# A change to a kernel

A Trainium2 kernel in raw Bass. Each change is traced through the code before it is run; then its result is given, and at the end why.

## The inputs

From the reference program:

~~~python
D_MODEL = 1024
BATCH = 1
SEQ = 2048
DEPTH = 1
CHUNK = 64
WINDOW = 128
WIN_CHUNKS = WINDOW // CHUNK
A_HEADS = 8
A_KV_HEADS = 2
A_HEAD_DIM = 64
A_GROUP = A_HEADS // A_KV_HEADS
A_WIDTH = A_HEADS * A_HEAD_DIM
A_KV_WIDTH = A_KV_HEADS * A_HEAD_DIM
B_HEADS = 4
B_KEY_DIM = 64
B_VAL_DIM = 128
B_QK_WIDTH = B_HEADS * B_KEY_DIM
B_WIDTH = B_HEADS * B_VAL_DIM
B_GATE_RANK = 16
B_GATE_NORM = 16.0
N_BRANCHES = 2
RMS_EPS = 1e-6
NEG_INF = -1e30
SPLIT_SIZES = (A_WIDTH, A_KV_WIDTH, A_KV_WIDTH, A_WIDTH,
               B_QK_WIDTH, B_QK_WIDTH, B_WIDTH, B_WIDTH,
               B_GATE_RANK, N_BRANCHES * D_MODEL)
D_IN = (A_WIDTH + 2 * A_KV_WIDTH + A_WIDTH + 2 * B_QK_WIDTH + 2 * B_WIDTH
        + B_GATE_RANK + N_BRANCHES * D_MODEL)
kernel_name = "hybrid_swa_sink_gla_adaln"
_drawn_inputs = setup_inputs
def setup_inputs(seed: int = 0) -> dict:
    key = jax.random.key(seed)
    ks = jax.random.split(key, 14)
    f32 = jnp.float32
    x = jax.random.normal(ks[0], (BATCH, SEQ, D_MODEL), f32)
    c = jax.random.normal(ks[1], (BATCH, D_MODEL), f32)
    ada_w = jax.random.normal(ks[2], (DEPTH, D_MODEL, 3 * D_MODEL), f32) * (0.5 * D_MODEL ** -0.5)
    ada_b = jax.random.normal(ks[3], (DEPTH, 3 * D_MODEL), f32) * 0.02
    norm_g = 1.0 + 0.02 * jax.random.normal(ks[4], (DEPTH, D_MODEL), f32)
    w_in = jax.random.normal(ks[5], (DEPTH, D_MODEL, D_IN), f32) * (D_MODEL ** -0.5)
    w_alpha = jax.random.normal(ks[6], (DEPTH, B_GATE_RANK, B_QK_WIDTH), f32) * (B_GATE_RANK ** -0.5)
    b_alpha = jax.random.normal(ks[7], (DEPTH, B_QK_WIDTH), f32) * 0.1
    sinks = jax.random.normal(ks[8], (DEPTH, A_HEADS), f32) * 0.5
    head_norm_g = 1.0 + 0.02 * jax.random.normal(ks[9], (DEPTH, B_VAL_DIM), f32)
    w_branch_a = jax.random.normal(ks[10], (DEPTH, A_WIDTH, D_MODEL), f32) * (A_WIDTH ** -0.5)
    w_branch_b = jax.random.normal(ks[11], (DEPTH, B_WIDTH, D_MODEL), f32) * (B_WIDTH ** -0.5)
    w_out = jax.random.normal(ks[12], (DEPTH, D_MODEL, D_MODEL), f32) * (D_MODEL ** -0.5)
    final_norm_g = 1.0 + 0.02 * jax.random.normal(ks[13], (D_MODEL,), f32)
    return {"x": x, "c": c, "ada_w": ada_w, "ada_b": ada_b, "norm_g": norm_g,
            "w_in": w_in, "w_alpha": w_alpha, "b_alpha": b_alpha, "sinks": sinks,
            "head_norm_g": head_norm_g, "w_branch_a": w_branch_a, "w_branch_b": w_branch_b,
            "w_out": w_out, "final_norm_g": final_norm_g}
def setup_inputs(seed=0):
    import zlib
    import numpy as np
    out = dict(_drawn_inputs(seed))
    spreads = {}
    factors = {'ada_b': 5.238,
     'norm_g': 8.0,
     'b_alpha': 8.0,
     'sinks': 8.0,
     'head_norm_g': 29.23,
     'final_norm_g': 7.645}
    for name, (base, spread) in spreads.items():
        noise = np.random.default_rng([zlib.crc32(name.encode()), seed]).standard_normal(out[name].shape)
        drawn = base * np.exp(spread * noise) if base else spread * noise
        out[name] = __import__('jax').numpy.asarray(drawn.astype(out[name].dtype))
    for name, factor in factors.items():
        out[name] = (out[name] * factor).astype(out[name].dtype)
    return out
~~~

## The kernel

This version passes the check below. Parts that the changes do not touch are left out, as marked.

~~~python
import numpy as np
import concourse.bass as bass
from concourse import mybir
P = 128
D = 1024
SEQ = 2048
NT = 512
TILES = SEQ // NT
KB_D = D // P
TB = NT // P
CHUNK = 64
A_HEADS, A_GROUP, A_DIM = 8, 4, 64
WIN = 2 * CHUNK
B_HEADS, B_K, B_V = 4, 64, 128
RANK = 16
EPS = 1e-6
MASKED = 1e33
SINK_SCALE = 8.0
RSQRT_MAGIC = 0x5F3759DF
QA, KA, VA, GA, QB, KB, VB, GB, ZA, ZM = 0, 512, 640, 768, 1280, 1536, 1792, 2304, 2816, 2832
PANELS = [
    ("w_in", [(QA, 512)]),
# ... lines 23 to 36 left out
P_QA, P_KVQ, P_GA, P_KZ, P_VB, P_GB = range(6)
P_ZM = (6, 7, 9, 10)
P_BR = (8, 11)
P_OUT = (12, 13)
SLOTS = 4 * len(PANELS)
DUOS = 4 * len(PANELS)
RING = 7
STAGES = 2
WIDTH = [sum(n for _, n in cols) for _, cols in PANELS]
FILLS = SLOTS + 8
MOD_GROUPS = [(0, D), (D, D + 512), (D + 512, 2 * D)]
DVE_BLOCKS = 4
def first_fill(slot):
    return slot + sum(min(max(slot - 4 * p, 0), 4) for p in P_BR)
def build(nc, x, c, ada_w, ada_b, norm_g, w_in, w_alpha, b_alpha, sinks, head_g, w_br_a, w_br_b, w_out,
          final_g, ada_b_row, ident_in, suffix_in, chunks_in, dist_in, out):
    F32, F32R, I32 = mybir.dt.float32, mybir.dt.float32r, mybir.dt.int32
    ACT, ALU, AX = mybir.ActivationFunctionType, mybir.AluOpType, mybir.AxisListType
    KIB = 1024
    cursor = [(nc.sbuf_base + 63) // 64 * 64]
    def place(name, shape, dt=F32, at=None):
        size = 4 * int(np.prod(shape[1:]))
        offset = cursor[0] if at is None else at
        if at is None:
            cursor[0] += (size + 31) // 32 * 32
        return nc.alloc_sbuf_tensor_at(name, shape, dt, offset=offset)
    def region(kib):
        at = cursor[0]
        cursor[0] += kib * KIB
        return at
    r_h, r_y, r_qv, r_hi, r_lo = region(32), region(32), region(16), region(16), region(16)
    h_hi = place("h_hi", [P, KB_D, NT], F32R, at=r_h)
    h_lo = place("h_lo", [P, KB_D, NT], F32R, at=r_h + 16 * KIB)
    y_hi = place("y_hi", [P, 8, NT], F32R, at=r_y)
    y_lo = place("y_lo", [P, 8, NT], F32R, at=r_y + 16 * KIB)
    probs = place("probs", [P, 2, A_GROUP, WIN], at=r_y + 8 * KIB)
    v_win = place("v_win", [P, 2, TB, P], at=r_y + 12 * KIB)
    probsT = place("probsT", [P, 2, A_GROUP, P], at=r_y + 24 * KIB)
    res = place("res", [P, TB, D], at=r_y)
    squares = place("squares", [P, D], at=r_y + 16 * KIB)
    qT = place("qT", [P, 4, NT], at=r_qv)
    vb = place("vb", [P, TB, 512], at=r_qv + 8 * KIB)
    gate_a = place("gate_a", [P, 4, NT], at=r_qv)
    gate_b = place("gate_b", [P, 4, NT], at=r_qv + 8 * KIB)
    xn = place("xn", [P, TB, D], at=r_qv)
    ya = place("ya", [P, TB, 512], at=r_hi)
    yb = place("yb", [P, TB, 512], at=r_hi + 8 * KIB)
    m_hi = place("m_hi", [P, KB_D, NT], F32R, at=r_hi)
    qbT = place("qbT", [P, 2, NT], at=r_lo)
    kb = place("kb", [P, TB, 256], at=r_lo + 4 * KIB)
    la = place("la", [P, TB, 256], at=r_lo + 8 * KIB)
    lscr = place("lscr", [P, TB, 256], at=r_lo + 12 * KIB)
    m_lo = place("m_lo", [P, KB_D, NT], F32R, at=r_lo)
    w_hi_at, w_lo_at = region(4 * RING), region(4 * RING)
    w_split_hi = place("w_split_hi", [P, RING, 2, 512], F32R, at=w_hi_at)
    w_split_lo = place("w_split_lo", [P, RING, 2, 512], F32R, at=w_lo_at)
    ss_at = [r_y, r_y + 16 * KIB, w_hi_at + 4 * KIB * (RING - 4), w_lo_at + 4 * KIB * (RING - 4)]
    ada_ss = [place(f"ada_ss{k}", [P, 2 * D], at=ss_at[k // 2] + 8 * KIB * (k % 2)) for k in range(KB_D)]
    ada_gt = [place(f"ada_gt{k}", [P, 2, D], at=r_hi + 8 * KIB * k) for k in range(KB_D // 2)]
    stage = [place(f"stage{i}", [P, 2, 512]) for i in range(STAGES)]
    kT = place("kT", [P, CHUNK + NT])
    vT = place("vT", [P, CHUNK + NT])
    state = place("state", [P, 4, 256])
    dist = place("dist", [P, 2, WIN])
    ident = place("ident", [P, P])
    suffix = place("suffix", [P, P])
    chunks = place("chunks", [P, 2])
    gate_row = place("gate_row", [P, D])
    final_row = place("final_row", [P, D])
    w_al = place("w_al", [RANK + 1, 256])
    zaT = place("zaT", [RANK + 1, NT])
    za = place("za", [P, TB, RANK])
    ones = state[:, 0, 0:P]
    tmp = place("tmp", [P, 2, 512])
    tmp2 = place("tmp2", [P, 2, 512])
    small = place("small", [P, 336])
    h_plain = [tmp2[:, 0, :], tmp2[:, 1, :], tmp[:, 0, :], tmp[:, 1, :]]
    assert cursor[0] <= nc.sbuf_usable_end, cursor[0]
    used = [0]
    def cell(n):
        a = used[0]
        used[0] += n
        return small[:, a:a + n]
    c_col, c_tanh, c_silu = cell(8), cell(8), cell(8)
    shift, gscale, modb, norm_col = cell(8), cell(8), cell(16), cell(8)
    half_g, sink8 = cell(1), cell(8)
    maxs, nmax, esink, sums, rden = (cell(32).rearrange("p (u j) -> p u j", j=4) for _ in range(5))
    decay = cell(16)
    ssq_x, ssq_o, ssq_f = cell(4), cell(16), cell(4)
    rs_x, rs_o, rs_f = cell(4), cell(16), cell(4)
    rs_m, rs_t = cell(16), cell(16)
    assert used[0] <= 336, used
    def psum(name, shape):
        return nc.alloc_psum_tensor(name, shape, F32)
    acc = [psum(f"acc{i}", [P, 512]) for i in range(2)]
    ps_s = psum("ps_s", [P, 4, 256])
    ps_t = psum("ps_t", [P, 2, 512])
    ps_y = psum("ps_y", [P, 512])
    ps_o = psum("ps_o", [P, 512])
    first_banks = [ps_t[:, 0, :], ps_t[:, 1, :], ps_s[:, 0:2, :].rearrange("p a n -> p (a n)"),
                   ps_s[:, 2:4, :].rearrange("p a n -> p (a n)"), ps_y[:], ps_o[:], ps_t[:, 0, :], ps_t[:, 1, :]]
    mod_banks = [(ps_y[:], ps_o[:]), (acc[0][:],), (acc[1][:],)]
    names = """consts_loaded rows_loaded ident_loaded c_loaded stored
        w_ready w_used acc_full
        c_tanh_done silu_ready ss_summed shift_full scale_full shift_ready gt_summed gscale_ready gate_full gate_ready
        x_squared x_scaled xT_full h_hi_ready h_ready
        gate_tanh vT_full v_ready
        scores_full scores_read negmax probs_ready ptrans_full ptrans_read pv_full y_scaled
        zaT_full zaT_ready z_full log_ready la_ready cum_full decay_ready kb_ready kv_full state_ready
        o_full o_squared o_gated yb_ready yT_full yT_hi_ready yT_ready
        m_plain m_hi_ready m_ready res_ready res_squared result_ready
        dve_step act_step pool_step pe_turn pool_turn""".split()
    S = {n: nc.alloc_semaphore(n) for n in names}
    acc_free = [nc.alloc_semaphore(f"acc_free{i}") for i in range(2)]
    xT_read = [nc.alloc_semaphore(f"xT_read{i}") for i in range(2)]
    x_loaded = [nc.alloc_semaphore(f"x_loaded{i}") for i in range(TB)]
    res_loaded = [nc.alloc_semaphore(f"res_loaded{i}") for i in range(TB)]
    ss_loaded = [[nc.alloc_semaphore(f"ss_loaded{n}_{k}") for k in range(KB_D)] for n in range(len(MOD_GROUPS))]
    gt_loaded = [nc.alloc_semaphore(f"gt_loaded{k}") for k in range(KB_D // 2)]
    stage_loaded = [nc.alloc_semaphore(f"stage_loaded{i}") for i in range(STAGES)]
    (consts_loaded, rows_loaded, ident_loaded, c_loaded, stored,
     w_ready, w_used, acc_full,
     c_tanh_done, silu_ready, ss_summed, shift_full, scale_full, shift_ready, gt_summed, gscale_ready, gate_full, gate_ready,
     x_squared, x_scaled, xT_full, h_hi_ready, h_ready,
     gate_tanh, vT_full, v_ready,
     scores_full, scores_read, negmax, probs_ready, ptrans_full, ptrans_read, pv_full, y_scaled,
     zaT_full, zaT_ready, z_full, log_ready, la_ready, cum_full, decay_ready, kb_ready, kv_full, state_ready,
     o_full, o_squared, o_gated, yb_ready, yT_full, yT_hi_ready, yT_ready,
     m_plain, m_hi_ready, m_ready, res_ready, res_squared, result_ready,
     dve_step, act_step, pool_step, pe_turn, pool_turn) = (S[n] for n in names)
    CONSTS = 9
    def may_fill(t, f):
        return t * (FILLS // 2) + (f // 2 + 1)
    def filled(t, f):
        return t * FILLS + (f + 1)
    def w_src(panel, duo):
        matrix = PANELS[panel][0]
        if matrix == "w_br":
            return (w_br_a if duo < 2 else w_br_b), 2 * P * (duo % 2)
        return (w_in if matrix == "w_in" else w_out), 2 * P * duo
    loads_of = [len(PANELS[d // 4][1]) for d in range(DUOS)]
    loads_upto = [sum(n for e, n in enumerate(loads_of[:d + 1]) if e % STAGES == d % STAGES) for d in range(DUOS)]
    loads_tile = [sum(n for e, n in enumerate(loads_of) if e % STAGES == i) for i in range(STAGES)]
    def x_block(t, i):
        return x[bass.ds(t * NT + i * P, P), :]
    block = nc.Block()
    with block:
        @block.sync
        def _(sp):
            sp.dma_start(c_col, c).then_inc(c_loaded, 16)
            sp.dma_start(ident[:], ident_in).then_inc(ident_loaded, 16)
            for i in range(TB):
                sp.dma_start(xn[:, i, :], x[i * P:(i + 1) * P, :]).then_inc(x_loaded[i], 16)
            def load_duo(d):
                src, row = w_src(d // 4, d % 4)
                col = 0
                for first, n in PANELS[d // 4][1]:
                    sp.dma_start(stage[d % STAGES][:, :, col:col + n],
                                 src[row:row + 2 * P, first:first + n].rearrange("(k p) n -> p k n", p=P)
                                 ).then_inc(stage_loaded[d % STAGES], 16)
                    col += n
            for n, (m0, m1) in enumerate(MOD_GROUPS):
                if n == 1:
                    for d in range(STAGES):
                        load_duo(d)
                for k in range(KB_D):
                    sp.dma_start(ada_ss[k][:, m0:m1], ada_w[k * P:(k + 1) * P, m0:m1]).then_inc(ss_loaded[n][k], 16)
            with sp.Fori(0, TILES) as t:
                for d in range(STAGES, DUOS + STAGES):
                    sp.wait_ge(w_ready, t * DUOS + (d - STAGES + 1))
                    load_duo(d % DUOS)
            for xl in x_loaded:
                sp.wait_ge(xl, 16 * (TILES + 1))
            for i in range(STAGES):
                sp.wait_ge(stage_loaded[i], TILES * (16 * loads_tile[i]) + 16 * loads_upto[i])
            sp.wait_ge(stored, 16 + 16 * TB * TILES)
        @block.gpsimd
        def _(pool):
            with pool.Fori(0, TILES) as t:
                for d in range(DUOS):
                    n, r, s = WIDTH[d // 4], d % RING, d % STAGES
                    pool.wait_ge(stage_loaded[s], t * (16 * loads_tile[s]) + 16 * loads_upto[d])
                    pool.wait_ge(w_used, t * DUOS + (d + 1))
                    pool.sem_inc(pool_turn, 1)
                    if d // 4 == P_QA:
                        def split_as(z, k):
                            return z[:, r, k, :].rearrange("p (j g e) -> p j g e", g=2, j=4)
                        parts = [(split_as(w_split_hi, k), split_as(w_split_lo, k),
                                  stage[s][:, k, :].rearrange("p (g j e) -> p j g e", g=2, j=4)) for k in range(2)]
                    else:
                        parts = [(w_split_hi[:, r, :, :n], w_split_lo[:, r, :, :n], stage[s][:, :, :n])]
                    for hi, _, raw in parts:
                        last = nc.gpsimd.tensor_scalar(hi, raw, 1.0, 1.0, ALU.mult, ALU.mult)
                    last.then_inc(pool_step, 1)
                    pool.wait_ge(pool_step, t * DUOS + (d + 1))
                    for hi, lo, raw in parts:
                        last = nc.gpsimd.tensor_tensor(lo, raw, hi.bitcast(F32), ALU.subtract)
                    last.then_inc(w_ready, 1)
        @block.tensor
        def _(pe):
            mm = nc.tensor.matmul
            def x_transpose(bank, T, k):
                for i in range(TB):
                    last = nc.tensor.transpose(bank[:, i * P:(i + 1) * P], xn[:, i, k * P:(k + 1) * P], ident[:])
                last.then_inc(xT_full, 1)
            pe.sem_inc(w_used, RING - 4)
            pe.wait_ge(silu_ready, 1)
            def weigh(n):
                m0, m1 = MOD_GROUPS[n]
                for k in range(DVE_BLOCKS, KB_D):
                    pe.wait_ge(ss_loaded[n][k], 16)
                    for bank, a in zip(mod_banks[n], range(m0, m1, 512)):
                        mm(bank, c_silu[:, k:k + 1].to_broadcast([P, P]), ada_ss[k][:, a:a + 512],
                           start=k == DVE_BLOCKS, stop=False)
                pe.wait_ge(ss_summed, n + 1)
                for bank, a in zip(mod_banks[n], range(m0, m1, 512)):
                    last = mm(bank, ones, ada_ss[0][:, a:a + 512], start=False, stop=True)
                return last
# ... lines 255 to 270 left out
            with pe.Fori(0, TILES) as t:
                def three(o, a_hi, a_lo, b_hi, b_lo, start, stop):
                    first = mm(o, a_hi, b_hi, start=start, stop=False)
                    mm(o, a_hi, b_lo, start=False, stop=False)
                    return first, mm(o, a_lo, b_hi, start=False, stop=stop)
                def weights(panel, k, cols):
                    r = (4 * panel + k // 2) % RING
                    return w_split_hi[:, r, k % 2, cols], w_split_lo[:, r, k % 2, cols]
# ... lines 279 to 294 left out
                def transposed(panel, f, c0, b, ks, first, last_fill, ready=None):
                    b_hi, b_lo = b
                    def step(k, start, stop):
                        w_hi, w_lo = weights(panel, k, slice(c0, c0 + P))
                        return three(acc[f % 2][:], w_hi, w_lo, b_hi[:, k, :], b_lo[:, k, :], start, stop)
                    fill(f, panel, ks, first, last_fill, step, ready)
                def by_token(panel, f, i, n, a, first, last_fill, ready=None):
                    a_hi, a_lo = a
                    tok = slice(i * P, (i + 1) * P)
                    def step(k, start, stop):
                        w_hi, w_lo = weights(panel, k, slice(0, n))
                        return three(acc[f % 2][:, :n], a_hi[:, k, tok], a_lo[:, k, tok], w_hi, w_lo, start, stop)
                    fill(f, panel, ks_all, first, last_fill, step, ready)
                def evacuated(f):
                    pe.wait_ge(acc_free[f % 2], may_fill(t, f) + 1)
                ks_all = list(range(KB_D))
                h = (h_hi, h_lo)
                def dense(s):
# ... lines 313 to 331 left out
                    else:
                        by_token(panel, f, b, 512, (m_hi, m_lo), first, last_fill,
                                 ready=(m_ready, lambda k: k + 1, True) if panel == P_OUT[0] and first else None)
                def scores(u):
                    pair, g = u // 2, u % 2
# ... lines 337 to 344 left out
                    for j in range(A_GROUP):
                        for c2 in range(2):
                            at = pair * P + c2 * CHUNK
                            last = mm(ps_s[c2 * CHUNK:(c2 + 1) * CHUNK, j, 0:WIN], qT[rows, j, at:at + CHUNK],
                                      kT[rows, at:at + WIN], start=True, stop=True)
                    last.then_inc(scores_full, 1)
                def adaln_gate():
                    pe.wait_ge(gt_summed, 1)
                    for half in range(2):
                        last = mm(ps_s[:, 2 * half:2 * half + 2, :], ones, ada_gt[0][:, 0, half * 512:half * 512 + 512],
                                  start=True, stop=True)
                    last.then_inc(gate_full, 1)
                def v_transpose():
                    evacuated(first_fill(4 * P_KVQ + 1))
                    for c2 in range(2):
                        for i in range(TB):
                            at = i * P + c2 * CHUNK
                            last = nc.tensor.transpose(ps_t[:, c2, i * P:(i + 1) * P], vT[:, at:at + WIN], ident[:])
                    last.then_inc(vT_full, 1)
                def transpose_probs(u):
                    pe.wait_ge(probs_ready, t * 8 + (u + 1))
                    if u == 0:
                        pe.wait_ge(v_ready, t + 1)
                    if u >= 2:
                        pe.wait_ge(ptrans_read, t * 8 + (u - 1))
                    for j in range(A_GROUP):
                        last = nc.tensor.transpose(ps_t[:, u % 2, j * P:(j + 1) * P], probs[:, u % 2, j, :], ident[:])
                    last.then_inc(ptrans_full, 1)
                def attend(u):
# ... lines 374 to 380 left out
                    for j in range(A_GROUP):
                        for c2 in range(2):
                            queries = slice(c2 * CHUNK, (c2 + 1) * CHUNK)
                            last = mm(ps_y[queries, j * A_DIM:(j + 1) * A_DIM], probsT[:, u % 2, j, queries],
                                      v_win[:, c2, pair, vc], start=True, stop=True)
                    last.then_inc(pv_full, 1)
                def y_transpose(n):
                    if n == 0:
                        pe.wait_ge(y_scaled, t * 8 + 8)
                    if n == 4:
                        pe.wait_ge(yb_ready, t + 1)
                    if n >= 2:
                        pe.wait_ge(yT_ready, t * 8 + (n - 1))
                    src = ya if n < 4 else yb
                    for i in range(TB):
                        last = nc.tensor.transpose(ps_t[:, n % 2, i * P:(i + 1) * P],
                                                   src[:, i, (n % 4) * P:(n % 4 + 1) * P], ident[:])
                    last.then_inc(yT_full, 1)
                def za_transpose():
                    evacuated(first_fill(4 * P_KZ + 2))
                    evacuated(first_fill(4 * P_KZ + 3))
                    for i in range(TB):
                        last = nc.tensor.transpose(ps_t[0:RANK, 0, i * P:(i + 1) * P], za[:, i, :], ident[:])
                    last.then_inc(zaT_full, 1)
                def decay_logits():
                    pe.wait_ge(zaT_ready, t + 1)
                    pe.wait_ge(scores_read, t * 8 + 8)
                    for i in range(TB):
                        last = mm(ps_s[:, i, :], zaT[:, i * P:(i + 1) * P], w_al[:], start=True, stop=True)
                    last.then_inc(z_full, 1)
                def suffix_sums():
                    pe.wait_ge(la_ready, t + 1)
                    pe.wait_ge(y_scaled, t * 8 + 8)
                    for i in range(TB):
                        mm(ps_s[:, i, :], suffix[:], la[:, i, :], start=True, stop=True)
                    for i in range(TB):
                        for hp in range(2):
                            a = hp * 8 + 2 * i
                            last = mm(ps_y[:, a:a + 2], la[:, i, hp * P:(hp + 1) * P], chunks[:], start=True, stop=True)
                    last.then_inc(cum_full, 1)
                def key_values(i):
                    if i == 0:
                        pe.wait_ge(kb_ready, t + 1)
                        evacuated(first_fill(4 * P_VB + 2))
                        evacuated(first_fill(4 * P_VB + 3))
                    else:
                        pe.wait_ge(state_ready, t * 4 + i)
                    pe.sem_inc(pe_turn, 1)
                    for c2 in range(2):
                        rows = slice(c2 * CHUNK, (c2 + 1) * CHUNK)
                        for hd in range(B_HEADS):
                            hp, low = hd // 2, hd % 2
                            last = mm(ps_s[low * B_K:(low + 1) * B_K, 2 * c2, hp * P:(hp + 1) * P], kb[rows, i, hd * B_K:(hd + 1) * B_K],
                                      vb[rows, i, hd * B_V:(hd + 1) * B_V], start=True, stop=True)
                    last.then_inc(kv_full, 1)
                def read_state(i):
                    pe.wait_ge(state_ready, t * 4 + (i + 1))
                    if i == 0:
                        evacuated(first_fill(4 * P_KVQ + 2))
# ... lines 440 to 443 left out
                    for c2 in range(2):
                        tok = slice(i * P + c2 * CHUNK, i * P + (c2 + 1) * CHUNK)
                        for hd in range(B_HEADS):
                            hp, low = hd // 2, hd % 2
                            rows = slice(low * B_K, (low + 1) * B_K)
                            last = mm((ps_o, ps_y)[low][c2 * CHUNK:(c2 + 1) * CHUNK, hp * B_V:(hp + 1) * B_V],
                                      qbT[rows, hp, tok], state[rows, (2 * i + c2) % 4, hp * P:(hp + 1) * P],
                                      start=True, stop=True)
                    last.then_inc(o_full, 1)
                for s in range(SLOTS):
# ... lines 454 to 474 left out
                    if 21 <= s < 25:
                        read_state(s - 21)
                    if 27 <= s < 31:
                        y_transpose(s - 23)
                    if 51 <= s < 55:
                        for k in (2 * (s - 51), 2 * (s - 51) + 1):
                            if k == 0:
                                pe.wait_ge(x_scaled, (t + 1) + 1)
                            if k >= 2:
                                pe.wait_ge(xT_read[k % 2], (t + 1) * 4 + k // 2)
                            x_transpose(ps_t[:, k % 2, :], t + 1, k)
        @block.vector
        def _(dve):
            V = nc.vector
            steps = [0]
            DVE_BEFORE, DVE_TILE = 41, 91
            def link(ins, t=None):
                ins.then_inc(dve_step, 1)
                steps[0] += 1
                if t is None:
                    dve.wait_ge(dve_step, steps[0])
                else:
                    dve.wait_ge(dve_step, t * DVE_TILE + (DVE_BEFORE + steps[0]))
            def rsqrt(out_, sq, n, count, t):
                m, a = rs_m[:, :count], rs_t[:, :count]
                link(V.tensor_scalar(m, sq, 1.0 / n, EPS, ALU.mult, ALU.add), t)
                V.tensor_scalar(out_.bitcast(I32), m.bitcast(I32), -0.5, float(RSQRT_MAGIC), ALU.mult, ALU.add)
                link(V.tensor_scalar(a, m, -0.5, None, ALU.mult), t)
                for _ in range(3):
                    if count == 1:
                        link(V.scalar_tensor_tensor(m, out_, a, out_, ALU.mult, ALU.mult), t)
                    else:
                        link(V.tensor_tensor(m, out_, out_, ALU.mult), t)
                        link(V.tensor_tensor(m, m, a, ALU.mult), t)
                    link(V.scalar_tensor_tensor(out_, m, 1.5, out_, ALU.add, ALU.mult), t)
            def x_scale(T, t):
                dve.wait_ge(x_squared, T + 1)
                rsqrt(rs_x, ssq_x, D, TB, t)
                for i in range(TB):
                    last = V.tensor_scalar(xn[:, i, :], xn[:, i, :], rs_x[:, i:i + 1], None, ALU.mult)
                last.then_inc(x_scaled, 1)
            def affine(T, k, bank, buf):
                dve.wait_ge(xT_full, T * KB_D + (k + 1))
                V.tensor_scalar(buf, bank, gscale[:, k:k + 1], shift[:, k:k + 1], ALU.mult, ALU.add
                                ).then_inc(xT_read[0], 1)
            def h_low(T, k, buf):
                dve.wait_ge(h_hi_ready, T * KB_D + (k + 1))
                V.tensor_tensor(h_lo[:, k, :], buf, h_hi[:, k, :].bitcast(F32), ALU.subtract).then_inc(h_ready, 1)
            V.memset(kT[:, 0:CHUNK], 0.0)
            V.memset(vT[:, 0:CHUNK], 0.0)
            V.memset(state[:, 3, :], 0.0)
            V.memset(ones, 1.0)
            V.memset(zaT[:], 1.0)
            dve.wait_ge(c_tanh_done, 1)
            link(V.scalar_tensor_tensor(c_silu, c_tanh, 1.0, c_col, ALU.add, ALU.mult))
            V.tensor_scalar(c_silu, c_silu, 0.5, None, ALU.mult).then_inc(silu_ready, 1)
            dve.wait_ge(silu_ready, 1)
            def to_columns(row, buf, out_):
                row3, buf3 = (r.rearrange("p (k n) -> p k n", n=P) for r in (row, buf))
                link(V.tensor_tensor(buf3, row3, ident[:].unsqueeze(1).to_broadcast([P, 4, P]), ALU.mult))
                return V.tensor_reduce(out=out_, in_=buf3, op=ALU.add, axis=AX.X)
            def finish_scale(n, buf):
                four = slice(4 * n, 4 * n + 4)
                dve.wait_ge(scale_full, n + 1)
                link(to_columns(mod_banks[1 + n][0], buf, gscale[:, four]))
                link(V.tensor_tensor(gscale[:, four], gscale[:, four], modb[:, 8 + 4 * n:12 + 4 * n], ALU.add))
                V.scalar_tensor_tensor(gscale[:, four], gscale[:, four], 1.0, norm_col[:, four], ALU.add, ALU.mult
                                       ).then_inc(gscale_ready, 1)
                dve.wait_ge(gscale_ready, n + 1)
                dve.sem_inc(acc_free[n], 1)
            x_scale(0, None)
            def weigh(parts, loaded):
                total = parts[0]
                for k, part in enumerate(parts):
                    dve.wait_ge(loaded[k], 16)
                    if k == 0:
                        last = V.tensor_scalar(total, part, c_silu[:, 0:1], None, ALU.mult)
                    else:
                        last = V.scalar_tensor_tensor(total, part, c_silu[:, k:k + 1], total, ALU.mult, ALU.add)
                    if k < len(parts) - 1:
                        link(last)
                return last
            def weigh_group(n):
                weigh([ada_ss[k][:, MOD_GROUPS[n][0]:MOD_GROUPS[n][1]] for k in range(DVE_BLOCKS)], ss_loaded[n]
                      ).then_inc(ss_summed, 1)
            weigh_group(0)
            weigh_group(1)
            dve.wait_ge(ident_loaded, 16)
            dve.wait_ge(shift_full, 1)
            for n in range(2):
                link(to_columns(mod_banks[0][n], h_plain[2 + n], shift[:, 4 * n:4 * n + 4]))
            dve.wait_ge(consts_loaded, 16 * CONSTS)
            V.tensor_tensor(shift, shift, modb[:, 0:8], ALU.add).then_inc(shift_ready, 1)
            link(V.tensor_scalar(sink8, sink8, SINK_SCALE, None, ALU.mult))
            link(V.tensor_scalar(half_g, half_g, 0.5, None, ALU.mult))
            weigh_group(2)
            finish_scale(0, h_plain[2])
            affine(0, 0, first_banks[0], h_plain[0])
            affine(0, 2, first_banks[2], h_plain[2])
            h_low(0, 0, h_plain[0])
            h_low(0, 1, h_plain[1])
            dve.wait_ge(h_ready, 1)
            finish_scale(1, h_plain[0])
            affine(0, 4, first_banks[4], h_plain[0])
            h_low(0, 2, h_plain[2])
            h_low(0, 3, h_plain[3])
            dve.wait_ge(h_ready, 3)
            affine(0, 6, first_banks[6], h_plain[2])
# ... lines 583 to 587 left out
            dve.wait_ge(gate_full, 1)
            V.tensor_tensor(gate_row[:], gate_row[:], ps_s[:].rearrange("p a n -> p (a n)"), ALU.add
                            ).then_inc(gate_ready, 1)
            dve.wait_ge(gate_ready, 1)
            link(V.tensor_scalar(gate_row[:], gate_row[:], 0.5, None, ALU.mult))
            assert steps[0] == DVE_BEFORE, steps
            steps[0] = 0
            with dve.Fori(0, TILES) as t:
                def freed(f):
                    dve.wait_ge(acc_free[f % 2], may_fill(t, f) + 1)
                def gate(f, b, out_):
                    dve.wait_ge(gate_tanh, t * 8 + (b + 1))
                    V.scalar_tensor_tensor(out_, tmp[:, b % 2, :], 1.0, acc[f % 2][:], ALU.add, ALU.mult
                                           ).then_inc(acc_free[f % 2], 1)
                def bias_and_max(u):
                    pair, g, b = u // 2, u % 2, u % 2
                    dve.wait_ge(scores_full, t * 8 + (u + 1))
                    for j in range(A_GROUP):
                        slope = 2.0 ** -(A_GROUP * g + j + 1)
                        last = V.scalar_tensor_tensor(probs[:, b, j, :], dist[:, 1 if pair else 0, :],
                                                      -SINK_SCALE * slope, ps_s[:, j, 0:WIN], ALU.mult, ALU.add)
                    last.then_inc(scores_read, 1)
                    dve.wait_ge(scores_read, t * 8 + (u + 1))
                    link(V.tensor_reduce(out=maxs[:, u, :], in_=probs[:, b, :, :], op=ALU.max, axis=AX.X), t)
                    link(V.tensor_tensor(maxs[:, u, :], maxs[:, u, :], sink8[:, 4 * g:4 * g + 4], ALU.max), t)
                    V.tensor_tensor(esink[:, u, :], sink8[:, 4 * g:4 * g + 4], maxs[:, u, :], ALU.subtract)
                    V.tensor_scalar(nmax[:, u, :], maxs[:, u, :], -1.0 / SINK_SCALE, None, ALU.mult).then_inc(negmax, 1)
                def denominators(u):
                    dve.wait_ge(probs_ready, t * 8 + (u + 1))
                    link(V.tensor_tensor(sums[:, u, :], sums[:, u, :], esink[:, u, :], ALU.add), t)
                    link(V.reciprocal(rden[:, u, :], sums[:, u, :]), t)
                def scale_and_gate(u):
                    pair, g = u // 2, u % 2
                    if g == 0:
                        freed(first_fill(4 * P_GA + pair))
                    dve.wait_ge(pv_full, t * 8 + (u + 1))
                    for j in range(A_GROUP):
                        cols = slice((A_GROUP * g + j) * A_DIM, (A_GROUP * g + j + 1) * A_DIM)
                        last = V.scalar_tensor_tensor(ya[:, pair, cols], ps_y[:, j * A_DIM:(j + 1) * A_DIM],
                                                      rden[:, u, j:j + 1], ya[:, pair, cols], ALU.mult, ALU.mult)
                    last.then_inc(y_scaled, 1)
                def y_low(n):
                    dve.wait_ge(yT_hi_ready, t * 8 + (n + 1))
                    V.scalar_tensor_tensor(y_lo[:, n, :], ps_t[:, n % 2, :], 0.5 if n < 4 else half_g,
                                           y_hi[:, n, :].bitcast(F32), ALU.mult, ALU.subtract).then_inc(yT_ready, 1)
                def update_state(i):
                    dve.wait_ge(kv_full, t * 4 + (i + 1))
                    for c2 in range(2):
                        ch = 2 * i + c2
                        for hp in range(2):
                            cols = slice(hp * P, (hp + 1) * P)
                            last = V.scalar_tensor_tensor(state[:, ch % 4, cols], state[:, (ch - 1) % 4, cols],
                                                          decay[:, hp * 8 + ch:hp * 8 + ch + 1],
                                                          ps_s[:, 2 * c2, cols],
                                                          ALU.mult, ALU.add)
                        if c2 == 0:
                            link(last, t)
                    last.then_inc(state_ready, 1)
                    dve.wait_ge(state_ready, t * 4 + (i + 1))
                def final_rsqrt(i):
                    dve.wait_ge(res_squared, t * 4 + (i + 1))
                    rsqrt(rs_f[:, i:i + 1], ssq_f[:, i:i + 1], D, 1, t)
                def final_scale(i):
                    V.scalar_tensor_tensor(res[:, i, :], res[:, i, :], rs_f[:, i:i + 1], final_row[:],
                                           ALU.mult, ALU.mult).then_inc(result_ready, 1)
                def merge(s, q, j):
# ... lines 654 to 668 left out
                    dve.wait_ge(m_hi_ready, t * 8 + (n + 1))
                    V.tensor_tensor(m_lo[:, n, :], tmp[:, j % 2, :], m_hi[:, n, :].bitcast(F32), ALU.subtract
                                    ).then_inc(m_ready, 1)
                for s in range(SLOTS):
# ... lines 673 to 688 left out
                    if s == 6:
                        dve.wait_ge(stored, t * (16 * TB) + 16)
                        dve.wait_ge(vT_full, t + 1)
                        V.tensor_copy(v_win[:].rearrange("p w i c -> p (w i c)"), ps_t[:].rearrange("p w n -> p (w n)")
                                      ).then_inc(v_ready, 1)
                    if 0 <= s - 7 < 8:
                        bias_and_max(s - 7)
                    if 0 <= s - 9 < 8:
                        scale_and_gate(s - 9)
                    if 0 <= s - 8 < 8:
                        denominators(s - 8)
                    if s == 16:
                        dve.wait_ge(zaT_full, t + 1)
                        V.tensor_copy(zaT[0:RANK, :], ps_t[0:RANK, 0, :]).then_inc(zaT_ready, 1)
                    if s == 18:
                        dve.wait_ge(log_ready, t + 1)
                        V.scalar_tensor_tensor(la[:], ps_s[:], 0.0, lscr[:], ALU.min, ALU.subtract).then_inc(la_ready, 1)
                        V.tensor_copy(kT[:, 0:CHUNK], kT[:, NT:NT + CHUNK])
                        V.tensor_copy(vT[:, 0:CHUNK], vT[:, NT:NT + CHUNK])
                        link(V.tensor_copy(dist[:, 0, :], dist[:, 1, :]), t)
                    if s == 19:
                        dve.wait_ge(decay_ready, t + 1)
                        V.tensor_tensor(kb[:], kb[:], lscr[:], ALU.mult).then_inc(kb_ready, 1)
                    if 20 <= s < 24:
                        update_state(s - 20)
                        y_low(s - 20)
                    if 21 <= s < 25:
                        i = s - 21
                        freed(first_fill(4 * P_GB + i))
                        dve.wait_ge(o_squared, t * 4 + (i + 1))
                        for low, o in enumerate((ps_o, ps_y)):
                            heads = yb[:, i, :].rearrange("p (h l e) -> p l h e", l=2, e=B_V)[:, low]
                            last = V.tensor_tensor(heads, heads, o[:, 0:256].rearrange("p (h e) -> p h e", e=B_V), ALU.mult)
                        last.then_inc(o_gated, 1)
                    if s == 25:
                        dve.wait_ge(o_squared, t * 4 + 4)
                        rsqrt(rs_o, ssq_o, B_V, 4 * TB, t)
                        dve.wait_ge(o_gated, t * 4 + 4)
                        yb3 = yb[:].rearrange("p i (h e) -> p (i h) e", e=B_V)
                        V.tensor_tensor(yb3, yb3, rs_o.unsqueeze(2).to_broadcast([P, 4 * TB, B_V]), ALU.mult
                                        ).then_inc(yb_ready, 1)
                    if 27 <= s < 31:
# ... lines 731 to 757 left out
                    if s == 55:
                        final_rsqrt(3)
                        final_scale(3)
                assert steps[0] == DVE_TILE, steps
        @block.scalar
        def _(act):
            A = nc.scalar.activation
            steps = [0]
            ACT_BEFORE, ACT_TILE = 3, 5
            def link(ins, t=None):
                ins.then_inc(act_step, 1)
                steps[0] += 1
                if t is None:
                    act.wait_ge(act_step, steps[0])
                else:
                    act.wait_ge(act_step, t * ACT_TILE + (ACT_BEFORE + steps[0]))
            act.sem_inc(stored, 16)
            act.wait_ge(c_loaded, 16)
            A(c_tanh, c_col, ACT.Tanh, scale=0.5).then_inc(c_tanh_done, 1)
            for dst, src in ((modb, ada_b), (norm_col, norm_g), (half_g, head_g),
                             (sink8, sinks.partition_broadcast(P)),
                             (suffix[:], suffix_in), (chunks[:], chunks_in), (dist[:], dist_in)):
                act.dma_start(dst, src).then_inc(consts_loaded, 16)
            act.dma_start(w_al[0:RANK, :], w_alpha).then_inc(consts_loaded, 16)
            act.dma_start(w_al[RANK:RANK + 1, :], b_alpha).then_inc(consts_loaded, 16)
            def x_square(T, t, blocks=(0, 1, 2, 3)):
                junk = squares[:] if t is not None else tmp2[:].rearrange("p a n -> p (a n)")
                for i in blocks:
                    act.wait_ge(x_loaded[i], 16 * T + 16)
                    square = A(junk, xn[:, i, :], ACT.Square, accum_out=ssq_x[:, i:i + 1])
                    if i == 3:
                        square.then_inc(x_squared, 1)
                    else:
                        link(square, t)
            def affine(T, k, bank, buf):
                act.wait_ge(xT_full, T * KB_D + (k + 1))
                A(buf, bank, ACT.Identity, bias=shift[:, k:k + 1], scale=gscale[:, k:k + 1]).then_inc(xT_read[1], 1)
            def h_high(T, k, buf):
                act.wait_ge(xT_read[k % 2], T * 4 + (k // 2 + 1))
                A(h_hi[:, k, :], buf, ACT.Copy).then_inc(h_hi_ready, 1)
            x_square(0, None)
            for k in range(0, KB_D, 2):
# ... lines 800 to 811 left out
            with act.Fori(0, TILES) as t:
                def store(i):
                    act.wait_ge(result_ready, t * 4 + (i + 1))
                    act.dma_start(out[bass.ds(t * NT + i * P, P), :], res[:, i, :]).then_inc(stored, 16)
                for s in range(SLOTS):
# ... lines 817 to 821 left out
                    if panel == P_QA:
                        A(qT[:, b, :], a[:], ACT.Copy).then_inc(acc_free[f % 2], 1)
                    if panel == P_KVQ and b >= 2:
                        A(qbT[:, b - 2, :], a[:], ACT.Copy, scale=B_K ** -0.5).then_inc(acc_free[f % 2], 1)
                    if panel == P_VB:
                        A(vb[:, b, :], a[:], ACT.Copy).then_inc(acc_free[f % 2], 1)
                    if panel in (P_GA, P_GB):
                        A(tmp[:, b % 2, :], a[:], ACT.Tanh, scale=0.5).then_inc(gate_tanh, 1)
# ... lines 830 to 832 left out
                    if 0 <= s - 8 < 8:
                        u = s - 8
                        act.wait_ge(ptrans_full, t * 8 + (u + 1))
                        A(probsT[:, u % 2, :, :].rearrange("p j q -> p (j q)"), ps_t[:, u % 2, :], ACT.Copy
                          ).then_inc(ptrans_read, 1)
                    if 0 <= s - 7 < 8:
                        u = s - 7
                        act.wait_ge(negmax, t * 8 + (u + 1))
                        for j in range(A_GROUP):
                            pr = probs[:, u % 2, j, :]
                            A(pr, pr, ACT.Exp, bias=nmax[:, u, j:j + 1], scale=1.0 / SINK_SCALE,
                              accum_out=sums[:, u, j:j + 1])
                        A(esink[:, u, :], esink[:, u, :], ACT.Exp, scale=1.0 / SINK_SCALE).then_inc(probs_ready, 1)
                    if s == 17:
                        act.wait_ge(z_full, t + 1)
                        link(A(lscr[:], ps_s[:], ACT.Abs), t)
                        link(A(lscr[:], lscr[:], ACT.Exp, scale=-1.0), t)
                        A(lscr[:], lscr[:], ACT.Ln, bias=1.0).then_inc(log_ready, 1)
                    if s == 19:
                        act.wait_ge(cum_full, t + 1)
                        A(lscr[:], ps_s[:], ACT.Exp)
                        A(decay, ps_y[:, 0:16], ACT.Exp).then_inc(decay_ready, 1)
                    if 21 <= s < 25:
                        i = s - 21
                        if i:
                            act.wait_ge(o_squared, t * 4 + i)
                        act.wait_ge(o_full, t * 4 + (i + 1))
                        for hd in range(B_HEADS):
                            hp, low = hd // 2, hd % 2
                            last = A(tmp2[:, 0, hd * B_V:(hd + 1) * B_V],
                                     (ps_o, ps_y)[low][:, hp * B_V:(hp + 1) * B_V], ACT.Square,
                                     accum_out=ssq_o[:, i * 4 + hd:i * 4 + hd + 1])
                        last.then_inc(o_squared, 1)
                    if 20 <= s < 24 or 27 <= s < 31:
# ... lines 867 to 870 left out
                    if panel in P_BR:
                        n = 4 * P_BR.index(panel) + b
                        act.wait_ge(m_plain, t * 8 + (n + 1))
                        A(m_hi[:, n, :], tmp[:, b % 2, :], ACT.Copy).then_inc(m_hi_ready, 1)
                    if s == 4 * P_BR[1] + 2:
                        act.wait_ge(m_ready, t * 8 + 6)
# ... lines 877 to 909 left out
def shape_constants():
    r = np.arange(P)
    ident = np.eye(P, dtype=np.float32)
    same = r[:, None] // CHUNK == r[None, :] // CHUNK
    suffix = (same & (r[:, None] > r[None, :])).astype(np.float32) / np.float32(16.0)
    chunks = (r[:, None] // CHUNK == np.arange(2)[None, :]).astype(np.float32) / np.float32(16.0)
    inner = np.abs(CHUNK + r[:, None] % CHUNK - np.arange(WIN)[None, :]).astype(np.float32)
    missing = (r[:, None] < CHUNK) & (np.arange(WIN)[None, :] < CHUNK)
    first = np.where(missing, np.float32(MASKED), inner)
    dist = np.ascontiguousarray(np.stack([first, inner], axis=1).astype(np.float32))
    return ident, suffix, chunks, dist
def kernel(x, c, ada_w, ada_b, norm_g, w_in, w_alpha, b_alpha, sinks, head_norm_g,
           w_branch_a, w_branch_b, w_out, final_norm_g):
    from concourse import bacc
    from concourse.bass_utils import run_bass_kernel_spmd
    def columns(a):
        return np.ascontiguousarray(np.asarray(a).reshape(-1, P).T)
# ... lines 927 to 930 left out
    ident, suffix, chunks, dist = shape_constants()
# ... lines 932 to 941 left out
    for name, value in inputs:
        value = np.ascontiguousarray(value)
        arrays["in_" + name] = value
        args.append(nc.dram_tensor("in_" + name, value.shape, mybir.dt.from_np(value.dtype), kind="ExternalInput").ap())
    out = nc.dram_tensor("out_0", (SEQ, D), mybir.dt.float32, kind="ExternalOutput").ap()
# ... lines 947 to 950 left out
~~~

## The check

Each version is built for the chip and then run in the instruction-level simulator with its race detector on. The run must end, and the outputs must be finite and agree with the reference within bounds. A version can fail by a data race, a semaphore race, a deadlock, NaN or inf, wrong values, a read of memory that it has not written, or a refusal by the build. The simulator fills memory that was never written with NaN and refuses most reads of bytes that still belong to an earlier tile. The race detector takes semaphore waits and drains, with what follows from them, as order. Queue order serves between TensorE's matmuls and transposes, except in the row-tile case below; on another engine it does not order a compute instruction's write after an earlier compute instruction's read, whatever the distance. It also counts as data races, when nothing orders them, two engines on one PSUM bank and 32-partition quadrant, reads included; two matmuls from different row tiles of one tiling mode into one bank and quadrant; and two Pool instructions in which different Q7 cores both read or both write the same 16 partitions, the cores being counted from each operand's start partition. A wait on an engine's compute instruction covers its earlier compute instructions. Most reads of SBUF or PSUM bytes last written under another tensor's name are refused, padding included.

## Change 1, to the kernel above

~~~diff
--- before.py
+++ after.py
@@ -99,7 +99,7 @@
     state = place("state", [P, 4, 256])
     dist = place("dist", [P, 2, WIN])
     ident = place("ident", [P, P])
-    suffix = place("suffix", [P, P])
+    suffix_r = place("suffix_r", [P, P], F32R)
     chunks = place("chunks", [P, 2])
     gate_row = place("gate_row", [P, D])
     final_row = place("final_row", [P, D])
@@ -109,6 +109,9 @@
     ones = state[:, 0, 0:P]
     tmp = place("tmp", [P, 2, 512])
     tmp2 = place("tmp2", [P, 2, 512])
+    la_hi = place("la_hi", [P, TB, 256], F32R, at=cursor[0] - 8 * KIB)
+    la_lo = place("la_lo", [P, TB, 256], F32R, at=cursor[0] - 4 * KIB)
+    suffix = state[:, 1, 0:P]
     small = place("small", [P, 336])
     h_plain = [tmp2[:, 0, :], tmp2[:, 1, :], tmp[:, 0, :], tmp[:, 1, :]]
     assert cursor[0] <= nc.sbuf_usable_end, cursor[0]
@@ -142,7 +145,7 @@
         x_squared x_scaled xT_full h_hi_ready h_ready
         gate_tanh vT_full v_ready
         scores_full scores_read negmax probs_ready ptrans_full ptrans_read pv_full y_scaled
-        zaT_full zaT_ready z_full log_ready la_ready cum_full decay_ready kb_ready kv_full state_ready
+        zaT_full zaT_ready z_full log_ready la_ready la_hi_ready la_split cum_full decay_ready kb_ready kv_full state_ready
         o_full o_squared o_gated yb_ready yT_full yT_hi_ready yT_ready
         m_plain m_hi_ready m_ready res_ready res_squared result_ready
         dve_step act_step pool_step pe_turn pool_turn""".split()
@@ -160,7 +163,7 @@
      x_squared, x_scaled, xT_full, h_hi_ready, h_ready,
      gate_tanh, vT_full, v_ready,
      scores_full, scores_read, negmax, probs_ready, ptrans_full, ptrans_read, pv_full, y_scaled,
-     zaT_full, zaT_ready, z_full, log_ready, la_ready, cum_full, decay_ready, kb_ready, kv_full, state_ready,
+     zaT_full, zaT_ready, z_full, log_ready, la_ready, la_hi_ready, la_split, cum_full, decay_ready, kb_ready, kv_full, state_ready,
      o_full, o_squared, o_gated, yb_ready, yT_full, yT_hi_ready, yT_ready,
      m_plain, m_hi_ready, m_ready, res_ready, res_squared, result_ready,
      dve_step, act_step, pool_step, pe_turn, pool_turn) = (S[n] for n in names)
@@ -409,10 +412,11 @@
                         last = mm(ps_s[:, i, :], zaT[:, i * P:(i + 1) * P], w_al[:], start=True, stop=True)
                     last.then_inc(z_full, 1)
                 def suffix_sums():
-                    pe.wait_ge(la_ready, t + 1)
+                    pe.wait_ge(la_split, t + 1)
                     pe.wait_ge(y_scaled, t * 8 + 8)
-                    for i in range(TB):
-                        mm(ps_s[:, i, :], suffix[:], la[:, i, :], start=True, stop=True)
+                    for i in range(0, TB, 2):
+                        for part in (la_hi, la_lo):
+                            mm(ps_s[:, i:i + 2, :], suffix_r[:], part[:, i:i + 2, :], start=part is la_hi, stop=part is la_lo)
                     for i in range(TB):
                         for hp in range(2):
                             a = hp * 8 + 2 * i
@@ -487,7 +491,7 @@
         def _(dve):
             V = nc.vector
             steps = [0]
-            DVE_BEFORE, DVE_TILE = 41, 91
+            DVE_BEFORE, DVE_TILE = 42, 91
             def link(ins, t=None):
                 ins.then_inc(dve_step, 1)
                 steps[0] += 1
@@ -564,6 +568,7 @@
             for n in range(2):
                 link(to_columns(mod_banks[0][n], h_plain[2 + n], shift[:, 4 * n:4 * n + 4]))
             dve.wait_ge(consts_loaded, 16 * CONSTS)
+            link(V.tensor_copy(suffix_r[:], suffix))
             V.tensor_tensor(shift, shift, modb[:, 0:8], ALU.add).then_inc(shift_ready, 1)
             link(V.tensor_scalar(sink8, sink8, SINK_SCALE, None, ALU.mult))
             link(V.tensor_scalar(half_g, half_g, 0.5, None, ALU.mult))
@@ -706,6 +711,8 @@
                         V.tensor_copy(kT[:, 0:CHUNK], kT[:, NT:NT + CHUNK])
                         V.tensor_copy(vT[:, 0:CHUNK], vT[:, NT:NT + CHUNK])
                         link(V.tensor_copy(dist[:, 0, :], dist[:, 1, :]), t)
+                        dve.wait_ge(la_hi_ready, t + 1)
+                        V.tensor_tensor(la_lo[:], la[:], la_hi[:].bitcast(F32), ALU.subtract).then_inc(la_split, 1)
                     if s == 19:
                         dve.wait_ge(decay_ready, t + 1)
                         V.tensor_tensor(kb[:], kb[:], lscr[:], ALU.mult).then_inc(kb_ready, 1)
@@ -776,7 +783,7 @@
             A(c_tanh, c_col, ACT.Tanh, scale=0.5).then_inc(c_tanh_done, 1)
             for dst, src in ((modb, ada_b), (norm_col, norm_g), (half_g, head_g),
                              (sink8, sinks.partition_broadcast(P)),
-                             (suffix[:], suffix_in), (chunks[:], chunks_in), (dist[:], dist_in)):
+                             (suffix, suffix_in), (chunks[:], chunks_in), (dist[:], dist_in)):
                 act.dma_start(dst, src).then_inc(consts_loaded, 16)
             act.dma_start(w_al[0:RANK, :], w_alpha).then_inc(consts_loaded, 16)
             act.dma_start(w_al[RANK:RANK + 1, :], b_alpha).then_inc(consts_loaded, 16)
@@ -848,6 +855,9 @@
                         link(A(lscr[:], ps_s[:], ACT.Abs), t)
                         link(A(lscr[:], lscr[:], ACT.Exp, scale=-1.0), t)
                         A(lscr[:], lscr[:], ACT.Ln, bias=1.0).then_inc(log_ready, 1)
+                    if s == 18:
+                        act.wait_ge(la_ready, t + 1)
+                        A(la_hi[:], la[:], ACT.Copy).then_inc(la_hi_ready, 1)
                     if s == 19:
                         act.wait_ge(cum_full, t + 1)
                         A(lscr[:], ps_s[:], ACT.Exp)
~~~

### Trace

1. Hunks in order.
- `suffix` [P, P] F32 becomes `suffix_r` [P, P] F32R, the same 512 bytes a partition.
- `la_hi` and `la_lo`, both [P, 4, 256] F32R, are placed 8 and 4 KiB below the cursor. `suffix` becomes `state[:, 1, 0:P]`.
- Semaphores `la_hi_ready` and `la_split` enter both name lists.
- `suffix_sums` waits for `la_split` and issues four F32R matmuls into `ps_s` instead of four F32 ones.
- `DVE_BEFORE` goes 41 to 42, with a linked `tensor_copy` into `suffix_r`.
- DVE at s == 18 waits for `la_hi_ready` and writes `la_lo`.
- The constant DMA's destination becomes the state slice.
- ACT at s == 18 waits for `la_ready` and writes `la_hi`.

2. Placement. `tmp` and `tmp2` are each 2 x 512 x 4 = 4096 bytes, a multiple of 32, and are the last things placed before the new lines. Hence cursor - 8 KiB is exactly the start of `tmp`, and cursor - 4 KiB the start of `tmp2`. `la_hi` covers `tmp` and `la_lo` covers `tmp2`, 4096 bytes each, and neither reaches `small` or `w_al`/`zaT`/`za`. The total does not grow. The names lists keep the same order on both sides, so unpacking stays aligned.

3. Does the constant survive in `state[:, 1, 0:P]` until it is copied? The setup memsets write `state[:, 3, :]` and `ones`, which is slot 0, columns 0 to 127. Slot 1 starts at element 256, so it is disjoint. The DMA count is 7 + 2 = 9 = `CONSTS`, and DVE waits for `16 * CONSTS` before `link(V.tensor_copy(suffix_r[:], suffix))`. The bytes are read under the name `state`, which the DMA also wrote. The first overwrite is `update_state(0)` with ch = 1, on DVE, long after the linked copy has been waited for. That closes write-after-read on the same engine. The read of slot 1 by ch = 2 comes after slot 1 is fully written, columns 0 to 255 over hp 0 and 1.

4. Step counts. Setup adds exactly one `link`, so 42 is right and the assert holds. In the tile, the new `tensor_tensor` increments `la_split` and not `dve_step`, so 91 stands. ACT adds no `link`, so 3 and 5 stand. Each new semaphore gets one increment per tile: `la_hi_ready` is t + 1 after tile t (1 for t = 0, 2 for t = 1, 4 for t = 3), and `la_split` likewise, matching the waits.

5. Is `tmp` free when ACT writes `la_hi`? P_GA is slots 8 to 11, where ACT writes `tmp[:, b % 2, :]` and DVE `gate` reads it. P_KZ is 12 to 15 and P_VB 16 to 19; the printed ACT lines for VB write `vb`. P_GB starts at 20. ACT waits for `la_ready`, carried by a DVE instruction that follows every DVE gate read of slots 8 to 11, and a wait covers earlier instructions. ACT's own earlier reads of `tmp`, through `h_high` on `h_plain[2]` and `[3]`, were waited for by DVE through `h_hi_ready` in `h_low`, so the same wait orders them. For tile 1 and later, the previous tile's merge use lies earlier on DVE; `m_hi` reads of `tmp` by ACT are waited for through `m_hi_ready`.

6. Is `tmp2` free when DVE writes `la_lo`? DVE waits for `la_hi_ready`. ACT instructions before it are covered, including the `o_squared` squares of the previous tile. ACT itself waited for `la_ready`, which covers all earlier DVE reads of `tmp2`, such as `h_low`. So DVE's write after its own read is ordered by semaphores, not by its queue. The same chain makes DVE's read of `la`, written by DVE two copies before, a waited read.

7. When are the overlaid bytes reused? The next `tmp` writer is ACT's Tanh at s = 20, and the next `tmp2` writer is ACT's Square at s = 21. ACT at s = 19 waits for `cum_full`, t + 1. That increment is on the last `ps_y` matmul, issued after all four split matmuls; matmuls complete in program order, as the Trainium skill's TensorE page states. PE had waited for `la_split`, so DVE's read of `la_hi` is also behind it. At t = 3 the chain is the same with count 4. Later printed readers take halves of `tmp` just rewritten under their own name: Tanh half 0, gate half 0; Square's output is junk. The merge lines are partly left out, but its printed read is `tmp[:, j % 2, :]`, slots after 24.

8. The matmuls. For i = 0, `ps_s[:, 0:2, :]` is 2 x 256 fp32 = 2048 bytes, one bank; for i = 2, the second. The moving operand [P, 2, 256] has the same 512 columns. `part is la_hi` is true for the first of each pair, so start clears that bank, and the `la_lo` matmul accumulates with stop. Groups are not interleaved in a bank. The Trainium skill's PSUM page says start clears bits over the whole bank of the written quadrants; here all 512 columns are covered by the same group, so nothing is lost. Both operands are F32R, and their producers write F32R: `tensor_copy` for `suffix_r`, ACT Copy for `la_hi`, `tensor_tensor` for `la_lo`. The last has the form of `h_lo`, with a bitcast to F32 of the high part.

9. Values. `suffix` holds 0 or 1/16, exact in a shortened mantissa, so no third product with a low half of the suffix is needed. `la_hi + la_lo` restores `la` to nearly fp32. The chunk totals still use F32 `la` and `chunks`. Exp of these sums keeps a small error.

10. PSUM neighbours. PE writes `ps_s` after `la_split`. DVE's read of `ps_s` into `la` is earlier, and ACT's Abs read is behind `log_ready`. `ps_y` readers are behind `y_scaled` 8(t + 1). The two added ACT and DVE instructions touch SBUF only, so no bank pairing is new.

11. Can the new cycle of waits hang? DVE at s = 18 now needs ACT at s = 18. ACT reaches that line after evacuating slot 18, so PE must have issued slot 18's fill. If PE ran `suffix_sums` before that fill, it would wait for `la_split`, which would need the fill: a cycle. The PE placement is in left-out lines 454 to 474, so this is not closed by a printed line. What is printed: `key_values(0)` needs slot 19 evacuated, and helpers such as `v_transpose` and `za_transpose` wait for evacuation of recent fills, which fits helpers issued after the slot's fill. No printed line supports the hanging order. ACT's other waits before the new one are those it already had, and `la_ready` needs only `log_ready` from s = 17.

12. Later use of `la`. The new ACT read of `la` is waited for by DVE before `la_split`, so any later DVE write of `m_lo` over it is ordered. PE's reads of `la` are behind `cum_full` for ACT, and for DVE through `decay_ready` at s = 19.

13. Weighing. No fault is established. The riskiest new access is `la_hi` and `la_lo` over `tmp` and `tmp2`, closed by `act.wait_ge(cum_full, t + 1)` ahead of the Tanh at s = 20. The remaining doubt is the unseen position of `suffix_sums` against slot 18's fill, a possible hang. The forecast is that the version passes.

Verdict before the run: it passes the check (chance of passing: 88 in 100).

### Result

The version passed the check.

## Why change 1 passed

A near version read memory that it had not written, or went out of bounds:

~~~text
RuntimeError: Attempt to read data for sbuf tensor suffix_103 (id: 60) accessed memory that's potentially conflicting with
  - tmp_99 (line 62, 
~~~

From that version to this one:

~~~diff
--- before.py
+++ after.py
@@ -112,5 +112,5 @@
     la_hi = place("la_hi", [P, TB, 256], F32R, at=cursor[0] - 8 * KIB)
     la_lo = place("la_lo", [P, TB, 256], F32R, at=cursor[0] - 4 * KIB)
-    suffix = place("suffix", [P, P], at=cursor[0] - 8 * KIB)
+    suffix = state[:, 1, 0:P]
     small = place("small", [P, 336])
     h_plain = [tmp2[:, 0, :], tmp2[:, 1, :], tmp[:, 0, :], tmp[:, 1, :]]
@@ -569,5 +569,5 @@
                 link(to_columns(mod_banks[0][n], h_plain[2 + n], shift[:, 4 * n:4 * n + 4]))
             dve.wait_ge(consts_loaded, 16 * CONSTS)
-            link(V.tensor_copy(suffix_r[:], suffix[:]))
+            link(V.tensor_copy(suffix_r[:], suffix))
             V.tensor_tensor(shift, shift, modb[:, 0:8], ALU.add).then_inc(shift_ready, 1)
             link(V.tensor_scalar(sink8, sink8, SINK_SCALE, None, ALU.mult))
@@ -784,5 +784,5 @@
             for dst, src in ((modb, ada_b), (norm_col, norm_g), (half_g, head_g),
                              (sink8, sinks.partition_broadcast(P)),
-                             (suffix[:], suffix_in), (chunks[:], chunks_in), (dist[:], dist_in)):
+                             (suffix, suffix_in), (chunks[:], chunks_in), (dist[:], dist_in)):
                 act.dma_start(dst, src).then_inc(consts_loaded, 16)
             act.dma_start(w_al[0:RANK, :], w_alpha).then_inc(consts_loaded, 16)
~~~

The new `suffix_r` is filled here from an F32 copy of `suffix_in`, and that copy needs scratch bytes that stay intact, under one name, from the DMA to the `tensor_copy`. The version takes `suffix = state[:, 1, 0:P]`. Before the copy, the printed setup writes to `state` are only `V.memset(state[:, 3, :], 0.0)` and `ones`, slot 0. Slot 1 is therefore untouched until `update_state(0)`, and the bytes are written and read as `state`. `dve.wait_ge(consts_loaded, 16 * CONSTS)` orders the DMA before `link(V.tensor_copy(suffix_r[:], suffix))`.

The near version placed `suffix` at `cursor[0] - 8 * KIB`, exactly the start of `tmp`. Its first 512 bytes are columns 0 to 127 of `tmp[:, 0, :]`, which is `h_plain[2]`. `link(to_columns(mod_banks[0][n], h_plain[2 + n], ...))` with n = 0 writes there as `tmp`, and no wait holds the constant DMA against it. The message names a read of `suffix_103` over bytes of `tmp_99`, which fits that write; the pair of instructions is likely this one, as the message is cut. The deciding rule is the stated check that most reads of bytes last written under another tensor's name are refused. That the lost constant would also corrupt the sums on a chip is not run.

The trace in hindsight. The forecast was right. Step 3 decided it: slot 1 of `state` against the two setup memsets, and `16 * CONSTS` = 9 DMAs. Step 3 did not mention the setup write to the `h_plain[2]` scratch in `tmp`, the place where the near version broke. Step 6 has a false count: "DVE's read of `la`, written by DVE two copies before" should be three copies, `kT`, `vT` and `dist`. Steps 5 and 7 lean on merge lines partly left out. Step 11 left open where `suffix_sums` stands against the slot 18 fill; the run ended, so that hang is settled in the simulator.

To carry over. When a constant's load is moved onto borrowed bytes, list every setup write to those bytes, aliases such as `h_plain` included, between the DMA and the copy that reads it, and check that the last writer used the reader's tensor name.
